# FFN seven-product block tiles: per-tile closures and split ring replaced by one software-pipelined loop with a fixed order on ScalarE and VectorE

A Trainium2 kernel in Tile, reviewed for correctness before it was run.

## The reference

~~~python
import jax, jax.numpy as jnp
from jax import lax
import numpy as np
D_MODEL = 1024
BATCH = 1
SEQ = 512
DEPTH = 2
CHUNK = 64
Q_BLOCK = 128
N_BRANCHES = 3
BRANCH_WIDTH = 512
SB_HEADS = 8
SB_HEAD_DIM = BRANCH_WIDTH // SB_HEADS
CONV_CHANNELS = BRANCH_WIDTH
CONV_WIDTH = 31
GLA_HEADS = 4
GLA_KEY_DIM = BRANCH_WIDTH // 2
GLA_VALUE_DIM = BRANCH_WIDTH
GLA_HEAD_K = GLA_KEY_DIM // GLA_HEADS
GLA_HEAD_V = GLA_VALUE_DIM // GLA_HEADS
GLA_GATE_RANK = 16
GLA_GATE_TAU = 16.0
D_FF = 2816
NORM_EPS = 1e-6
IN_WIDTHS = (
    BRANCH_WIDTH, BRANCH_WIDTH, BRANCH_WIDTH,
    2 * CONV_CHANNELS,
    GLA_KEY_DIM, GLA_KEY_DIM, GLA_VALUE_DIM,
    GLA_VALUE_DIM,
    GLA_GATE_RANK,
    N_BRANCHES * D_MODEL,
)
IN_WIDTH = sum(IN_WIDTHS)
kernel_name = "hybrid_stickbreak_conformer_gla_trunk"
def rms_norm(x, g):
    xf = x.astype(jnp.float32)
    y = xf * lax.rsqrt(jnp.mean(xf * xf, axis=-1, keepdims=True) + NORM_EPS)
    return (y * g.astype(jnp.float32)).astype(x.dtype)
def swiglu_ffn(h, w_gate, w_up, w_down):
    return (jax.nn.silu(h @ w_gate) * (h @ w_up)) @ w_down
def stick_breaking_attention(q, k, v):
    b, nh, s, dh = q.shape
    nb = s // Q_BLOCK
    q_blocks = q.reshape(b, nh, nb, Q_BLOCK, dh).transpose(2, 0, 1, 3, 4)
    key_pos = jnp.arange(s)
    scale = dh ** -0.5
    def one_block(args):
        q_blk, blk = args
        z = jnp.einsum('bhqd,bhkd->bhqk', q_blk, k).astype(jnp.float32) * scale
        query_pos = blk * Q_BLOCK + jnp.arange(Q_BLOCK)
        earlier = key_pos[None, :] < query_pos[:, None]
        log_keep = jnp.where(earlier, jax.nn.log_sigmoid(-z), 0.0)
        log_stick = lax.cumsum(log_keep, axis=3, reverse=True) - log_keep
        w = jnp.where(earlier, jnp.exp(jax.nn.log_sigmoid(z) + log_stick), 0.0)
        return jnp.einsum('bhqk,bhkd->bhqd', w.astype(v.dtype), v)
    out = lax.map(one_block, (q_blocks, jnp.arange(nb)))
    return out.transpose(1, 2, 0, 3, 4).reshape(b, nh, s, dh)
def conformer_conv(u_glu, conv_w, conv_b, ln_g, ln_b):
    a, g = jnp.split(u_glu, 2, axis=-1)
    u = a * jax.nn.sigmoid(g)
    y = lax.conv_general_dilated(
        u, conv_w[:, None, :], window_strides=(1,),
        padding=[(CONV_WIDTH - 1, 0)],
        dimension_numbers=('NWC', 'WIO', 'NWC'),
        feature_group_count=CONV_CHANNELS) + conv_b
    yf = y.astype(jnp.float32)
    mu = jnp.mean(yf, axis=-1, keepdims=True)
    var = jnp.mean(jnp.square(yf - mu), axis=-1, keepdims=True)
    yn = (yf - mu) * lax.rsqrt(var + NORM_EPS) * ln_g.astype(jnp.float32) + ln_b.astype(jnp.float32)
    return jax.nn.silu(yn).astype(u.dtype)
def gla_chunked(q, k, v, log_alpha):
    b, s, nh, dk = q.shape
    dv = v.shape[-1]
    n = s // CHUNK
    def to_chunks(t):
        return t.reshape(b, n, CHUNK, nh, t.shape[-1]).transpose(1, 0, 2, 3, 4)
    la_c = to_chunks(log_alpha.astype(jnp.float32))
    decay_to_end = lax.cumsum(la_c, axis=2, reverse=True) - la_c
    chunk_decay = jnp.exp(jnp.sum(la_c, axis=2))
    k_dec = to_chunks(k).astype(jnp.float32) * jnp.exp(decay_to_end)
    q_c = to_chunks(q).astype(jnp.float32) * (dk ** -0.5)
    v_c = to_chunks(v).astype(jnp.float32)
    def step(state, xs):
        q_n, k_n, v_n, lam = xs
        state = lam[..., None] * state + jnp.einsum('bchk,bchv->bhkv', k_n, v_n)
        return state, jnp.einsum('bchk,bhkv->bchv', q_n, state)
    state0 = jnp.zeros((b, nh, dk, dv), jnp.float32)
    _, o = lax.scan(step, state0, (q_c, k_dec, v_c, chunk_decay))
    return o.transpose(1, 0, 2, 3, 4).reshape(b, s, nh, dv).astype(v.dtype)
def hybrid_mixer(h, w_in, conv_w, conv_b, conv_ln_g, conv_ln_b,
                 gla_w_alpha, gla_b_alpha, gla_norm_g, w_branch, w_out):
    b, s, _ = h.shape
    proj = h @ w_in
    offsets = [int(o) for o in np.cumsum(IN_WIDTHS)[:-1]]
    (sb_q, sb_k, sb_v, conv_in, gla_q, gla_k, gla_v, gla_r, gla_lr,
     gate_logits) = jnp.split(proj, offsets, axis=-1)
    def heads(t, nh):
        return t.reshape(b, s, nh, -1)
    sb_out = stick_breaking_attention(
        heads(sb_q, SB_HEADS).transpose(0, 2, 1, 3),
        heads(sb_k, SB_HEADS).transpose(0, 2, 1, 3),
        heads(sb_v, SB_HEADS).transpose(0, 2, 1, 3))
    sb_out = sb_out.transpose(0, 2, 1, 3).reshape(b, s, BRANCH_WIDTH)
    conv_out = conformer_conv(conv_in, conv_w, conv_b, conv_ln_g, conv_ln_b)
    log_alpha = jax.nn.log_sigmoid((gla_lr @ gla_w_alpha + gla_b_alpha).astype(jnp.float32)) / GLA_GATE_TAU
    gla_o = gla_chunked(heads(gla_q, GLA_HEADS), heads(gla_k, GLA_HEADS),
                        heads(gla_v, GLA_HEADS), heads(log_alpha, GLA_HEADS))
    gla_o = rms_norm(gla_o, gla_norm_g.reshape(GLA_HEADS, GLA_HEAD_V))
    gla_out = gla_o.reshape(b, s, GLA_VALUE_DIM) * jax.nn.silu(gla_r)
    branches = jnp.stack([sb_out, conv_out, gla_out], axis=2)
    branch_d = jnp.einsum('bsgw,gwd->bsgd', branches, w_branch)
    gates = jax.nn.sigmoid(gate_logits.reshape(b, s, N_BRANCHES, D_MODEL))
    merged = jnp.sum(gates * branch_d, axis=2)
    return merged @ w_out
def setup_inputs(seed: int = 0) -> dict:
    key = jax.random.key(seed)
    ks = jax.random.split(key, 20)
    def nrm(k, shape, scale):
        return jax.random.normal(k, shape, jnp.float32) * scale
    L, D = DEPTH, D_MODEL
    return {
        "x": nrm(ks[0], (BATCH, SEQ, D), 1.0),
        "norm_pre": 1.0 + nrm(ks[1], (L, 3, D), 0.05),
        "norm_post": 1.0 + nrm(ks[2], (L, 3, D), 0.05),
        "ffn1_w_gate": nrm(ks[3], (L, D, D_FF), D ** -0.5),
        "ffn1_w_up": nrm(ks[4], (L, D, D_FF), D ** -0.5),
        "ffn1_w_down": nrm(ks[5], (L, D_FF, D), D_FF ** -0.5),
        "ffn2_w_gate": nrm(ks[6], (L, D, D_FF), D ** -0.5),
        "ffn2_w_up": nrm(ks[7], (L, D, D_FF), D ** -0.5),
        "ffn2_w_down": nrm(ks[8], (L, D_FF, D), D_FF ** -0.5),
        "w_in": nrm(ks[9], (L, D, IN_WIDTH), D ** -0.5),
        "conv_w": nrm(ks[10], (L, CONV_WIDTH, CONV_CHANNELS), CONV_WIDTH ** -0.5),
        "conv_b": nrm(ks[11], (L, CONV_CHANNELS), 0.02),
        "conv_ln_g": 1.0 + nrm(ks[12], (L, CONV_CHANNELS), 0.05),
        "conv_ln_b": nrm(ks[13], (L, CONV_CHANNELS), 0.02),
        "gla_w_alpha": nrm(ks[14], (L, GLA_GATE_RANK, GLA_KEY_DIM), GLA_GATE_RANK ** -0.5),
        "gla_b_alpha": nrm(ks[15], (L, GLA_KEY_DIM), 0.02),
        "gla_norm_g": 1.0 + nrm(ks[16], (L, GLA_VALUE_DIM), 0.05),
        "w_branch": nrm(ks[17], (L, N_BRANCHES, BRANCH_WIDTH, D), BRANCH_WIDTH ** -0.5),
        "w_out": nrm(ks[18], (L, D, D), D ** -0.5),
    }
def reference(x, norm_pre, norm_post, ffn1_w_gate, ffn1_w_up, ffn1_w_down,
              ffn2_w_gate, ffn2_w_up, ffn2_w_down, w_in, conv_w, conv_b,
              conv_ln_g, conv_ln_b, gla_w_alpha, gla_b_alpha, gla_norm_g,
              w_branch, w_out):
    for l in range(DEPTH):
        h = rms_norm(x, norm_pre[l, 0])
        x = x + 0.5 * rms_norm(swiglu_ffn(h, ffn1_w_gate[l], ffn1_w_up[l], ffn1_w_down[l]), norm_post[l, 0])
        h = rms_norm(x, norm_pre[l, 1])
        m = hybrid_mixer(h, w_in[l], conv_w[l], conv_b[l], conv_ln_g[l], conv_ln_b[l],
                         gla_w_alpha[l], gla_b_alpha[l], gla_norm_g[l], w_branch[l], w_out[l])
        x = x + rms_norm(m, norm_post[l, 1])
        h = rms_norm(x, norm_pre[l, 2])
        x = x + 0.5 * rms_norm(swiglu_ffn(h, ffn2_w_gate[l], ffn2_w_up[l], ffn2_w_down[l]), norm_post[l, 2])
    return x
_drawn_inputs = setup_inputs
def setup_inputs(seed=0):
    import zlib
    import numpy as np
    out = dict(_drawn_inputs(seed))
    spreads = {}
    factors = {'conv_ln_b': 4.672, 'gla_b_alpha': 8.0}
    for name, (base, spread) in spreads.items():
        noise = np.random.default_rng([zlib.crc32(name.encode()), seed]).standard_normal(out[name].shape)
        drawn = base * np.exp(spread * noise) if base else spread * noise
        out[name] = __import__('jax').numpy.asarray(drawn.astype(out[name].dtype))
    for name, factor in factors.items():
        out[name] = (out[name] * factor).astype(out[name].dtype)
    return out
~~~

## The kernel before

This version passed the check below.

Parts that the change does not touch are left out, as marked.

~~~python
from contextlib import ExitStack
import concourse.bass as bass
import concourse.tile as tile
from concourse import mybir
from concourse.masks import make_identity
from concourse._compat import with_exitstack
F32 = mybir.dt.float32
F32R = mybir.dt.float32r
AF = mybir.ActivationFunctionType
ALU = mybir.AluOpType
P = 128
D = 1024
S = 512
NT = S // P
KC = D // P
DFF = 2816
NF = DFF // P
HALF = 512
EPS = 1e-6
HEADS = 8
DH = 64
TAPS = 31
TAIL = 4
SLOTS = {"t": 16, "b": 4, "q": 10, "s": 14}
BANKS = {"pa": 2, "pb": 6}
GH = 4
GDK = 64
GDV = 128
CHUNK = 64
NCH = S // CHUNK
RANK = 16
C_Q, C_K, C_V = 0, 512, 1024
C_A, C_G = 1536, 2048
C_GQ, C_GK, C_GV, C_GR, C_LR, C_GATE = 2560, 2816, 3072, 3584, 4096, 4112
# ... lines 35 to 44 left out
):
    nc = tc.nc
    L = norm_pre.shape[0]
    PSUM = bass.MemoryType.PSUM
    const = ctx.enter_context(tc.tile_pool(name="const", bufs=1))
    resid = ctx.enter_context(tc.tile_pool(name="resid", bufs=1))
    wp = ctx.enter_context(tc.tile_pool(name="wp", bufs=5))
    tp = ctx.enter_context(tc.tile_pool(name="tp", bufs=1))
    gp = ctx.enter_context(tc.tile_pool(name="gp", bufs=2))
    mp = ctx.enter_context(tc.tile_pool(name="mp", bufs=1))
    sm = ctx.enter_context(tc.tile_pool(name="sm", bufs=4))
    psp = ctx.enter_context(tc.tile_pool(name="psp", bufs=1, space=PSUM))
    def mm(*a, **k):
        tc.keep_in_program_order(nc.tensor.matmul(*a, **k))
    def transpose(*a):
        tc.keep_in_program_order(nc.tensor.transpose(*a))
    def slot(name, dt=F32, tag="t"):
        return tp.tile([P, 512], dt, tag=tag, name=name, bufs=SLOTS[tag])
    def bank(n, tag="pb"):
        return psp.tile([P, 512], F32, tag=tag, name=n, bufs=BANKS[tag])
    ident = const.tile([P, P], F32, name="ident")
    make_identity(nc, ident)
    mhalf = const.tile([P, 8], F32, name="mhalf")
    nc.vector.memset(mhalf, -0.5)
    junk = const.tile([P, 512], mybir.dt.bfloat16, name="junk")
    strict = const.tile([P, P], F32, name="strict")
    nc.vector.memset(strict, 0.0)
    for c in range(2):
        blk = strict[:, c * CHUNK:(c + 1) * CHUNK]
        r = slice(c * CHUNK, (c + 1) * CHUNK)
        nc.vector.memset(strict[r, r], 1.0 / 16.0)
    nc.gpsimd.affine_select(out=strict, in_=strict, pattern=[[-1, P]], compare_op=ALU.is_gt,
                            fill=0.0, base=0, channel_multiplier=1)
    indic = const.tile([P, 2], F32, name="indic")
# ... lines 79 to 81 left out
    xh = resid.tile([P, KC, S], F32R, name="xh")
    xl = resid.tile([P, KC, S], F32R, name="xl")
    x_sb = [resid.tile([P, D], F32, name=f"x{i}") for i in range(NT)]
    def load_x(i):
        nc.sync.dma_start(x_sb[i], x_in[0, i * P:(i + 1) * P, :])
    def split(hi, lo, src):
        nc.scalar.copy(hi, src)
        nc.vector.tensor_tensor(lo, src, hi.bitcast(F32), op=ALU.subtract)
    spare = []
    def load_raw(parts):
        if not spare:
            r = wp.tile([P, 5, 512], F32, tag="raw", name="raw", bufs=3)
            spare.extend(r[:, 2 * j:2 * j + 2].rearrange("p q c -> p (q c)") for j in range(2))
        raw = spare.pop(0)
        for view, src in parts:
            nc.sync.dma_start(view(raw), src)
        return raw
    def load_w(parts, n):
        raw = load_raw(parts)
        hi = wp.tile([P, 1024], F32R, tag="whi", name="whi")
        lo = wp.tile([P, 1024], F32R, tag="wlo", name="wlo")
        split(hi[:, :n], lo[:, :n], raw[:, :n])
        return hi, lo
    def load_cols(w2d, c0, width=P):
        kc = w2d.shape[0] // P
        n = kc * width
        hi, lo = load_w([(lambda r: r[:, :n].rearrange("p (k c) -> p k c", c=width),
                          w2d[:, c0:c0 + width].rearrange("(k p) c -> p k c", p=P))], n)
        v = lambda t: t[:, :n].rearrange("p (k c) -> p k c", c=width)
        return v(hi), v(lo)
    def mm_cols(ps, wh, wl, ks=range(KC)):
        for k in ks:
            mm(ps, wh[:, k, :], xh[:, k, :], start=(k == 0), stop=False)
            mm(ps, wh[:, k, :], xl[:, k, :], start=False, stop=False)
            mm(ps, wl[:, k, :], xh[:, k, :], start=False, stop=(k == KC - 1))
    def proj_cols(w2d, c0, name, tag="pb"):
        wh, wl = load_cols(w2d, c0)
        ps = bank(name, tag)
        mm_cols(ps, wh, wl)
        return ps
    def proj_halves(w2d, c0, name, tag):
        wh, wl = load_cols(w2d, c0)
        ps = bank(name, tag)
        h = KC // 2
        mm_cols(ps, wh, wl, range(0, h))
        yield None
        mm_cols(ps, wh, wl, range(h, KC))
        yield ps
    def load_kcols(w2d, c0, width):
        nk = 1024 // width
        v = lambda r: r.rearrange("p (k c) -> p k c", c=width)
        out_ = []
        for k0 in range(0, KC, nk):
            hi, lo = load_w([(v, w2d[k0 * P:(k0 + nk) * P, c0:c0 + width].rearrange("(k p) c -> p k c", p=P))], 1024)
            out_ += [(v(hi)[:, k], v(lo)[:, k]) for k in range(nk)]
        return out_
    def mm_tok(o, i, w, first=True, half=None):
        t = slice(i * P, (i + 1) * P)
        for k in range(KC):
            if half is not None and k == KC // 2:
                half()
            wh, wl = w[k]
            mm(o, xh[:, k, t], wh, start=(first and k == 0), stop=False, skip_group_check=True)
            mm(o, xh[:, k, t], wl, start=False, stop=False, skip_group_check=True)
            mm(o, xl[:, k, t], wh, start=False, stop=(k == KC - 1), skip_group_check=True)
    def load_g(row):
        g = gp.tile([P, D], F32, tag="g", name="g")
        nc.sync.dma_start(g, row.unsqueeze(0).broadcast_to([P, D]))
        return g
    def rsqrt_eps(dst, src, n):
        nc.gpsimd.tensor_scalar(src, src, EPS, None, op0=ALU.add)
        nc.gpsimd.tensor_tensor(dst, src, mhalf[:, :n], op=ALU.pow)
    def rms(srcs):
        ss = sm.tile([P, 2], F32, tag="ss", name="ss")
        for h in range(2):
            nc.scalar.activation(junk, srcs[h], AF.Square, scale=1.0 / 32.0, accum_out=ss[:, h:h + 1])
        ms = sm.tile([P, 1], F32, tag="ms", name="ms")
        nc.vector.tensor_scalar(ms, ss[:, 0:1], ss[:, 1:2], EPS, op0=ALU.add, op1=ALU.add)
        rs = sm.tile([P, 1], F32, tag="rs", name="rs")
        nc.gpsimd.tensor_tensor(rs, ms, mhalf[:, 0:1], op=ALU.pow)
        return rs
    HS = [slice(h * HALF, (h + 1) * HALF) for h in range(2)]
    def pre_norm(i, gB, pooled=(), forms=None):
        t = slice(i * P, (i + 1) * P)
        hns = [slot("hn", tag="b") for j in range(2)]
        for j in pooled:
            nc.gpsimd.tensor_tensor(hns[j], x_sb[i][:, HS[j]], gB[:, HS[j]], op=ALU.mult)
        rs = rms([x_sb[i][:, c] for c in HS])
        for j in range(2):
            if j in pooled:
                nc.scalar.mul(hns[j], hns[j], rs)
            else:
                nc.vector.scalar_tensor_tensor(hns[j], x_sb[i][:, HS[j]], rs, gB[:, HS[j]], op0=ALU.mult, op1=ALU.mult)
        def arrive():
            pts = []
            for j, hn in enumerate(hns):
                pt = bank("pt")
                for k in range(4):
                    transpose(pt[:, k * P:(k + 1) * P], hn[:, k * P:(k + 1) * P], ident)
                src = pt.rearrange("p (k t) -> p k t", t=P)
                split(xh[:, 4 * j:4 * j + 4, t], xl[:, 4 * j:4 * j + 4, t], src)
                pts.append(src)
            if forms is not None:
                forms.arrive(i, pts)
        return arrive
    def post_norm(i, banks, gB, factor):
        rs = rms(banks)
        tn = []
        for h in range(2):
            t = slot("tn", tag="s")
            nc.vector.scalar_tensor_tensor(t, banks[h], factor, gB[:, HS[h]], op0=ALU.mult, op1=ALU.mult)
            tn.append(t)
        for h in range(2):
            x = x_sb[i][:, HS[h]]
            nc.vector.scalar_tensor_tensor(x, tn[h], rs, x, op0=ALU.mult, op1=ALU.add)
    def out_proj(w2d, nk, stat, tail, finish, upcoming, early):
        banks = [[bank(f"o{i}{h}", "pb" if i < 3 else "pa") for h in range(2)] for i in range(NT)]
        def mms(i, h, k, sh, sl, wh, wl):
            t = slice(i * P, (i + 1) * P)
            st, en = (k == 0), (k == nk - 1)
            mm(banks[i][h], sh[:, t], wh[:, HS[h]], start=st, stop=False)
            mm(banks[i][h], sh[:, t], wl[:, HS[h]], start=False, stop=False)
            mm(banks[i][h], sl[:, t], wh[:, HS[h]], start=False, stop=en)
        ld = lambda k: load_w([(lambda r: r, w2d[k * P:(k + 1) * P, :])], 1024)
        for k in range(nk - tail):
            wh, wl = ld(k)
            sh, sl = stat(k)
            for i in range(NT):
                for h in range(2):
                    mms(i, h, k, sh, sl, wh, wl)
        rest = [(k, ld(k), stat(k)) for k in range(nk - tail, nk)]
        for i in range(NT - 1):
            for h in range(2):
                for k, (wh, wl), (sh, sl) in rest:
                    mms(i, h, k, sh, sl, wh, wl)
            finish(i, banks[i])
        for n, (k, (wh, wl), (sh, sl)) in enumerate(rest):
            for h in range(2):
                mms(NT - 1, h, k, sh, sl, wh, wl)
            if upcoming and n == tail // 2 - 2:
                upcoming[0]()
        w = early() if early is not None else None
        finish(NT - 1, banks[NT - 1])
        return w
    class Forms:
        def __init__(self):
            self.first = []
            self.raw = None
            self.parts = {}
        def arrive(self, i, pts):
            if i < 2:
                row = [slot("xr").rearrange("p (k t) -> p k t", t=P) for src in pts]
                for r, src in zip(row, pts):
                    nc.scalar.copy(r, src)
                self.first.append(row)
                return
            if self.raw is None:
                self.raw = {n: [slot(n).rearrange("p (k t) -> p k t", k=2) for c in range(2)]
                            for n in ("T1", "T2", "T3", "T4")}
            first = self.first[i - 2]
            tok = slice((i - 2) * P, (i - 1) * P)
            for c in range(2):
                k = slice(2 * c, 2 * c + 2)
                t1, t2 = (self.raw[n][c][:, :, tok] for n in ("T1", "T2"))
                nc.vector.tensor_tensor(t1, first[0][:, k], pts[0][:, k], op=ALU.subtract)
                nc.vector.scalar_tensor_tensor(t2, t1, -1.0, pts[1][:, k], op0=ALU.mult, op1=ALU.subtract)
                for j, n in enumerate(("T3", "T4")):
                    nc.vector.tensor_tensor(self.raw[n][c][:, :, tok], t2, first[j][:, k], op=ALU.add)
        def finish(self):
            for n, tag in (("T3", "s"), ("T2", "s"), ("T1", "s"), ("T4", "b")):
                hi = [slot(n + "h", F32R, tag).rearrange("p (k t) -> p k t", k=2) for c in range(2)]
                lo = [slot(n + "l", F32R, tag).rearrange("p (k t) -> p k t", k=2) for c in range(2)]
                for c in range(2):
                    split(hi[c], lo[c], self.raw[n][c])
                self.parts[n] = [(hi[k // 2][:, k % 2], lo[k // 2][:, k % 2]) for k in range(4)]
            for n, k0, t0 in (("B11", 0, 0), ("B21", 4, 0), ("B22", 4, 256)):
                self.parts[n] = [(xh[:, k0 + k, t0:t0 + 256], xl[:, k0 + k, t0:t0 + 256]) for k in range(4)]
    class Ring:
        def __init__(self):
            self.n = 0
        def put(self, src):
            two = len(src.shape) == 3
            if self.n % 2 == 0:
                self.hi, self.lo = (wp.tile([P, 1024], F32R, tag=t, name=t).rearrange("p (f c) -> p f c", f=2)
                                    for t in ("whi", "wlo"))
            h = self.n % 2
            assert not (two and h)
            self.n += 2 if two else 1
            f = slice(0, 2) if two else slice(h, h + 1)
            src = src if two else src.unsqueeze(1)
            for j in range(f.start, f.stop):
                nc.scalar.copy(self.hi[:, j], src[:, j - f.start])
            nc.vector.tensor_tensor(self.lo[:, f], src, self.hi[:, f].bitcast(F32), op=ALU.subtract)
            v = lambda t: t.rearrange("p (k c) -> p k c", c=P)
            r = [(v(self.hi[:, j]), v(self.lo[:, j])) for j in range(f.start, f.stop)]
            return r if two else r[0]
    H0, H1 = slice(0, 256), slice(256, 512)
    def unit(w0, w1, c0, forms, ring, h, before):
        r = wp.tile([P, 5, 512], F32, tag="raw", name="raw", bufs=3)
        for w, q0 in ((w0, 0), (w1, 1)):
            for j in range(2):
                nc.sync.dma_start(r[:, q0 + 2 * j].rearrange("p (k c) -> p k c", c=P),
                                  w[j * 512:(j + 1) * 512, c0:c0 + P].rearrange("(k p) c -> p k c", p=P))
        add = lambda o, a, b: nc.vector.tensor_tensor(o, a, b, op=ALU.add)
        add(r[:, 4], r[:, 1], r[:, 3])
        add(r[:, 1], r[:, 1], r[:, 0])
        A, B, C = bank("A"), bank("B"), bank("C")
        def product(w, n, ps, first):
            wh, wl = w
            for k, (fh, fl) in enumerate(forms.parts[n]):
                for j, (a, b) in enumerate(((wh, fh), (wh, fl), (wl, fh))):
                    mm(ps[:, H0], a[:, k], b, start=(first and k == 0 and j == 0), stop=False, skip_group_check=True)
        cp = gp.tile([P, D], F32, tag="g", name="cp")
        p1, p7, u2, u4 = (cp[:, j * 256:(j + 1) * 256] for j in range(4))
        put = ring.put
        even = ring.n % 2 == 0
        if even:
            a11, s3 = put(r[:, 0:2])
            add(r[:, 0], r[:, 4], r[:, 0])
            s2, a12 = put(r[:, 0:3:2])
        else:
            a11 = put(r[:, 0])
            add(r[:, 0], r[:, 4], r[:, 0])
            s2, s3 = put(r[:, 0:2])
        product(a11, "B11", A, True)
        nc.scalar.copy(p1, A[:, H0])
        if even:
            add(r[:, 2], r[:, 2], r[:, 0])
            a22, s1 = put(r[:, 3:5])
        else:
            a12, s1 = put(r[:, 2:5:2])
            add(r[:, 2], r[:, 2], r[:, 0])
        product(s3, "T3", C, True)
        nc.scalar.copy(p7, C[:, H0])
        product(s2, "T2", A, False)
        nc.scalar.copy(u2, A[:, H0])
        if before is not None:
            before()
        if even:
            s4 = put(r[:, 2])
        else:
            s4, a22 = put(r[:, 2:4])
        product(a12, "B21", B, True)
        add(h[:, H0], B[:, H0], p1)
        product(s1, "T1", A, False)
        nc.scalar.copy(u4, A[:, H0])
        product(a22, "T4", C, False)
        nc.vector.tensor_tensor(u2, C[:, H0], u2, op=ALU.subtract)
        nc.vector.tensor_tensor(u4, p7, u4, op=ALU.subtract)
        product(s4, "B22", A, False)
        def after():
            nc.scalar.activation(h[:, H0], h[:, H0], AF.Silu)
            nc.scalar.activation(h[:, H1], A[:, H0], AF.Silu)
            nc.vector.tensor_tensor(h, cp[:, 512:1024], h, op=ALU.mult)
        return after
    def ffn_weights(wg, wu):
        return load_kcols(wg, 0, 256), load_kcols(wu, 0, 256)
    def mixer_weights(W):
        return load_kcols(W, C_V, 512)
    def ffn(wg, wu, wd, weights, forms, arrive, finish, upcoming, early, late, begin):
        if begin is None:
            wgt, wut = weights
        else:
            wgt = load_kcols(wg, 0, 256)
            begin(0)
            wut = load_kcols(wu, 0, 256)
            begin(1)
            arrive[0]()
        hk = []
        for i in range(NT):
            pf = bank("pf", "pb")
            mm_tok(pf[:, 0:256], i, wgt)
            if i + 1 < NT:
                arrive[i + 1]()
            mm_tok(pf[:, 256:512], i, wut, first=False)
            h = slot("ht", tag="s")
            nc.scalar.activation(h[:, 0:256], pf[:, 0:256], AF.Silu)
            nc.vector.tensor_tensor(h[:, 0:256], pf[:, 256:512], h[:, 0:256], op=ALU.mult)
            hk.append(h)
        hid = [None] * NF
        ring = Ring()
        def turn(f):
            pt = bank("pth", "pa")
            for i in range(NT):
                transpose(pt[:, i * P:(i + 1) * P], hk[i][:, f * P:(f + 1) * P], ident)
            hid[f] = slot("hid", tag="q")
            nc.scalar.copy(hid[f], pt)
        pg = proj_cols(wg, 2 * P, "pg")
        turn(0)
        turn(1)
        forms.finish()
        pu = proj_cols(wu, 2 * P, "pu")
        hid[2] = slot("hid")
        nc.scalar.activation(hid[2], pg, AF.Silu)
        nc.vector.tensor_tensor(hid[2], pu, hid[2], op=ALU.mult)
        spare.clear()
        last = None
        for f in range(3, NF):
            hid[f] = slot("hid", tag="t" if f < 18 else "q")
            last = unit(wg, wu, f * P, forms, ring, hid[f], last)
        last()
        late()
        def stat(f):
            sh, sl = slot("sh", F32R, "s"), slot("sl", F32R, "s")
            split(sh, sl, hid[f])
            return sh, sl
        return out_proj(wd, NF, stat, TAIL, finish, upcoming, early)
    def mixer(l, wv, arrive, finish, upcoming, early):
        W = w_in[l]
        NR = TAPS + 3
        cwr = mp.tile([P, 512], F32, tag="row", name="cwr")
        nc.sync.dma_start(cwr[0:TAPS], conv_w[l])
        nc.sync.dma_start(cwr[TAPS:TAPS + 1], conv_b[l].unsqueeze(0))
        nc.sync.dma_start(cwr[TAPS + 1:TAPS + 2], conv_ln_g[l].unsqueeze(0))
        nc.sync.dma_start(cwr[TAPS + 2:TAPS + 3], conv_ln_b[l].unsqueeze(0))
        wal = mp.tile([RANK + 1, 256], F32, tag="wal", name="wal")
        nc.sync.dma_start(wal[0:RANK], gla_w_alpha[l])
        nc.sync.dma_start(wal[RANK:RANK + 1], gla_b_alpha[l].unsqueeze(0))
        vcat = []
        for i in range(NT):
            pv = bank("pv", "pb")
            mm_tok(pv, i, wv, half=arrive[i + 1] if i + 1 < NT else None)
            row = []
            for j in range(2):
                v = slot("v", F32R).rearrange("p (h a d) -> p h a d", a=2, d=DH)
                split(v[:, :, 0, :], v[:, :, 1, :],
                      pv[:, j * 256:(j + 1) * 256].rearrange("p (h d) -> p h d", d=DH))
                row.append(v)
            vcat.append(row)
        cw = mp.tile([P, 4, NR], F32, tag="cw", name="cw")
        pc = bank("pc")
        for c in range(4):
            transpose(pc[:, c * NR:(c + 1) * NR], cwr[0:NR, c * P:(c + 1) * P], ident[:NR, :NR])
        nc.vector.tensor_copy(cw, pc[:, :4 * NR].rearrange("p (c r) -> p c r", r=NR))
        qk = {}
        def qk_pair(p, tag):
            for which, c0 in (("q", C_Q), ("k", C_K)):
                ps = None
                for ps in proj_halves(W, c0 + p * P, which, tag):
                    if ps is None:
                        yield
                for hh in range(2):
                    r = slice(hh * DH, (hh + 1) * DH)
                    if which == "q":
                        qs = slot("qs", F32R, "q")
                        nc.scalar.activation(qs[0:DH], ps[r], AF.Copy, scale=0.125)
                        nc.vector.scalar_tensor_tensor(qs[DH:P], ps[r], 0.125, qs[0:DH].bitcast(F32),
                                                       op0=ALU.mult, op1=ALU.subtract)
                        qk["q", 2 * p + hh] = qs
                    else:
                        kh, kl = slot("kh", F32R, "q"), slot("kl", F32R, "q")
                        nc.scalar.copy(kh[0:DH], ps[r])
                        nc.scalar.copy(kh[DH:P], ps[r])
                        nc.vector.tensor_tensor(kl[0:DH], ps[r], kh[0:DH].bitcast(F32), op=ALU.subtract)
                        nc.gpsimd.memset(kl[DH:P].bitcast(F32), 0.0)
                        qk["k", 2 * p + hh] = (kh, kl)
                yield
        later = mp.tile([P, 512], F32, tag="row", name="later")
# ... lines 440 to 444 left out
        GROUPS = ((0,), (1,), (2, 3))
        ROWS = ((3,), (2, 0), (1,))
        def att_scores(h):
# ... lines 448 to 450 left out
            for row in ROWS:
                z = bank("z")
                off = 0
                place = []
                for i in row:
                    n = (i + 1) * P
                    for w, m in enumerate((kh, kl)):
                        mm(z[:, off:off + n], qs[:, i * P:(i + 1) * P], m[:, 0:n],
                           start=(off == 0 and w == 0), stop=False, skip_group_check=True)
                    place.append((i, off, n))
                    off += n
# ... lines 462 to 465 left out
                for i, o, n in place:
# ... lines 467 to 469 left out
                    nc.gpsimd.memset(left[:, o + n - 1:o + n], 1.0)
                    back = lambda t, a, e: t[:, a:e][:, ::-1]
                    nc.vector.tensor_tensor_scan(
                        back(left, o, o + n - 1), back(keep, o + 1, o + n), back(later, 512 - n + 1, 512),
                        1.0, op0=ALU.mult, op1=ALU.max)
                    res[i] = (take, o)
                nc.vector.tensor_tensor(take[:, :off], take[:, :off], left[:, :off], op=ALU.mult)
            return res
        def att_split(a, off):
            sh, sl = slot("ash", F32R, "s"), slot("asl", F32R, "s")
            nc.scalar.copy(sh[:, :off], a[:, :off])
            nc.vector.tensor_tensor(sl[:, :off], a[:, :off], sh[:, :off].bitcast(F32), op=ALU.subtract)
            return sh, sl
        def att_weights(res):
            ws = []
            for grp in reversed(GROUPS):
                wt = bank("wt")
                off = 0
                cols = {}
# ... lines 489 to 494 left out
                ws.append((grp, cols, *att_split(wt, off)))
            return ws
        def att_values(h, ws):
            av = bank("av")
            first = True
            for grp, cols, wh, wl in ws:
                for kb in reversed(grp):
                    n = S - kb * P
                    src = slice(cols[kb], cols[kb] + n)
                    st = vcat[kb][h // 4][:, h % 4].rearrange("p a d -> p (a d)")
                    for m in (wh, wl):
                        mm(av[:, kb * P:], st, m[:, src], start=first,
                                         stop=False, skip_group_check=True)
                        first = False
            if sbT[h // 2] is None:
                sbT[h // 2] = slot("sbT", tag="b")
            dst = sbT[h // 2][(h % 2) * DH:(h % 2) * DH + DH]
            nc.scalar.copy(dst, av[DH:P])
            nc.vector.tensor_tensor(dst, av[0:DH], dst, op=ALU.add)
        ys = []
        taps = []
        def conv_in(c):
# ... lines 517 to 520 left out
            u = slot("u", tag="q")
            nc.vector.tensor_tensor(u, pa, sg, op=ALU.mult)
            y = slot("y")
            ys.append(y)
            tl = [(c, j, u, y) for j in range(TAPS - 1, -1, -1)]
            if c % 2:
# ... lines 527 to 531 left out
                while same or tl:
                    if tl:
                        taps.append(tl.pop(0))
                    if same:
                        taps.append(same.pop(0))
            else:
                taps.extend(tl)
        def conv_taps(n):
            for _ in range(min(n, len(taps))):
                c, j, u, y = taps.pop(0)
                back = TAPS - 1 - j
                if back == 0:
                    nc.vector.tensor_scalar(y, u, cw[:, c, j:j + 1], cw[:, c, TAPS:TAPS + 1],
                                            op0=ALU.mult, op1=ALU.add)
                else:
                    nc.vector.scalar_tensor_tensor(y[:, back:], u[:, :S - back], cw[:, c, j:j + 1], y[:, back:],
                                                   op0=ALU.mult, op1=ALU.add)
        lam = mp.tile([P, 2, NCH], F32, tag="lam", name="lam")
        gk, gm, gqT, gv = [], [], [], []
        n1 = 256 + RANK
        def gla_k_weights():
            wk = []
            for c0 in (0, 3, 6):
                nk = min(3, KC - c0)
                v = lambda r: r[:, :nk * n1].rearrange("p (k c) -> p k c", c=n1)
                rows = W[c0 * P:(c0 + nk) * P, :].rearrange("(k p) c -> p k c", p=P)
                hi, lo = load_w([(lambda r: v(r)[:, :, 0:256], rows[:, :, C_GK:C_GK + 256]),
                                 (lambda r: v(r)[:, :, 256:n1], rows[:, :, C_LR:C_LR + RANK])], nk * n1)
                wk += [(v(hi)[:, k], v(lo)[:, k]) for k in range(nk)]
            return wk
        def gla_k(wk):
            lrt = slot("lrt")
            for j in range(2):
                gk.append(slot("gk"))
            for i in range(NT):
                pk = bank("gk", "pa")
                mm_tok(pk[:, :n1], i, wk)
                nc.scalar.copy(gk[i // 2][:, (i % 2) * 256:(i % 2) * 256 + 256], pk[:, 0:256])
                nc.vector.tensor_copy(lrt[:, i * RANK:(i + 1) * RANK], pk[:, 256:n1])
                yield
            decay.append(gla_decay(lrt))
        decay = []
        def gla_decay(lrt):
            pl = bank("pl", "pa")
            for i in range(NT):
                transpose(pl[0:RANK, i * P:(i + 1) * P], lrt[:, i * RANK:(i + 1) * RANK], ident)
# ... lines 578 to 580 left out
            yield
            tc.keep_in_program_order(nc.scalar.preload_act_table_set("natural_log_exp_and_others"))
            for j in range(2):
                pa = bank("pal", "pa")
                for i in range(2):
                    mm(pa[:, i * 256:(i + 1) * 256],
                                     lrT[0:RANK + 1, (2 * j + i) * P:(2 * j + i + 1) * P], wal,
                                     start=(i == 0), stop=(i == 1), skip_group_check=True)
                r, a = slot("gr"), slot("ga")
                nc.vector.tensor_scalar(r, pa, 0.0, None, op0=ALU.min)
                nc.vector.scalar_tensor_tensor(a, r, 2.0, pa, op0=ALU.mult, op1=ALU.subtract)
                nc.scalar.activation(a, a, AF.Exp)
                nc.scalar.activation(a, a, AF.Ln, bias=1.0)
                m = slot("gm")
                nc.vector.tensor_tensor(m, r, a, op=ALU.subtract)
                gm.append(m)
            yield
            pm = bank("plam", "pa")
            for c in range(2):
                for i in range(NT):
                    mm(pm[:, (c * NT + i) * 2:(c * NT + i) * 2 + 2],
                                     gm[i // 2][:, (i % 2) * 256 + c * P:(i % 2) * 256 + (c + 1) * P], indic,
                                     start=(c == 0 and i == 0), stop=(c == 1 and i == NT - 1),
                                     skip_group_check=True)
            nc.scalar.activation(lam.rearrange("p c n -> p (c n)"), pm[:, 0:16], AF.Exp)
            for j in range(2):
                pd = bank("pd", "pa")
                mm(pd, strict, gm[j], start=True, stop=True)
                e = slot("ge")
                nc.scalar.activation(e, pd, AF.Exp)
                nc.vector.tensor_tensor(gk[j], gk[j], e, op=ALU.mult)
            yield
        def gla_q():
            for c in range(2):
                for ps in proj_halves(W, C_GQ + c * P, "gq", "pa"):
                    if ps is not None:
                        g = slot("gqT")
                        nc.scalar.mul(g, ps, 0.125)
                        gqT.append(g)
                    yield
        def gla_v(wv_):
            for i in range(NT):
                pv = bank("gv", "pa")
                mm_tok(pv, i, wv_)
                g = slot("gv")
                nc.scalar.copy(g, pv)
                gv.append(g)
                yield
        def chain():
# ... lines 630 to 645 left out
            for _ in range(NT):
                yield next(v_)
        tc.keep_in_program_order(nc.scalar.preload_act_table_set("sigmoid_and_others"))
        for _ in qk_pair(0, "pb"):
            pass
# ... lines 651 to 655 left out
        for h in range(HEADS):
            ahead = att_scores(h + 1) if h + 1 < HEADS else None
            ws = att_weights(res)
            res = ahead
            if res is None:
                for _ in fill:
                    pass
# ... lines 663 to 676 left out
        acc = [None] * KC
        def gate_branch(g, d, src, wb):
            pg = proj_cols(W, C_GATE + g * D + d * P, "gate")
            sg = slot("gs", tag="s")
            nc.scalar.activation(sg, pg, AF.Sigmoid)
            pb = bank("pb")
            wh, wl = wb
            for k in range(4):
                sh, sl = src[k]
                mm(pb, wh[:, k, :], sh, start=(k == 0), stop=False)
                mm(pb, wh[:, k, :], sl, start=False, stop=False)
                mm(pb, wl[:, k, :], sh, start=False, stop=(k == 3))
            return pb, sg
        def load_branch(g, d):
            wh, wl = load_cols(w_branch[l, g], d * P, 2 * P)
            return [(wh[:, :, c * P:(c + 1) * P], wl[:, :, c * P:(c + 1) * P]) for c in range(2)]
        def branch_split(tiles, tag):
            r = []
            for t in tiles:
                sh, sl = slot("brh", F32R, tag), slot("brl", F32R, tag)
                split(sh, sl, t)
                r.append((sh, sl))
            return r
        def gates(g, src, done):
            for d in range(0, KC, 2):
                wb = load_branch(g, d)
                for dd in (d, d + 1):
                    pb, sg = gate_branch(g, dd, src, wb[dd - d])
                    if acc[dd] is None:
                        acc[dd] = slot("acc", tag="q")
                        nc.vector.tensor_tensor(acc[dd], pb, sg, op=ALU.mult)
                    else:
                        nc.vector.tensor_tensor(sg, pb, sg, op=ALU.mult)
                        nc.gpsimd.tensor_tensor(acc[dd], acc[dd], sg, op=ALU.add)
                    if done is not None:
                        done(dd)
                    yield
        sb_gates = gates(0, branch_split(sbT, "s"), None)
        gnB = mp.tile([P, 512], F32, tag="row", name="gnB")
        nc.sync.dma_start(gnB, gla_norm_g[l].unsqueeze(0).broadcast_to([P, 512]))
        sgr = []
        def gla_gate(i):
            pr_ = bank("gr")
            mm_tok(pr_, i, wr)
            s_ = slot("sgr")
# ... lines 722 to 728 left out
        def gla_step(n, po, state):
# ... lines 730 to 738 left out
            st = mp.tile([P, 2, GDV], F32, tag="st", name="st", bufs=2)
# ... lines 740 to 756 left out
        def gla_norm(i, po):
            ms = sm.tile([P, GH], F32, tag="gms", name="gms")
# ... lines 759 to 762 left out
            rs = sm.tile([P, GH], F32, tag="grs", name="grs")
# ... lines 764 to 791 left out
        def ln_tokens(i):
# ... lines 793 to 796 left out
            bs = sm.tile([P, 6], F32, tag="bs", name="bs")
            nc.vector.bn_stats(bs, pt)
            mv = sm.tile([P, 2], F32, tag="mv", name="mv")
            nc.vector.bn_aggr(mv, bs)
            rs = sm.tile([P, 1], F32, tag="rs", name="rsc")
# ... lines 802 to 853 left out
    for idx, (l, s) in enumerate(subs):
# ... lines 855 to 863 left out
        ahead = forms
        def finish(i, banks, ahead=ahead):
            post_norm(i, banks, norms[0], 1.0 if s == 1 else 0.5)
            if len(norms) > 1:
# ... lines 868 to 884 left out
_INS = ["x", "norm_pre", "norm_post", "ffn1_w_gate", "ffn1_w_up", "ffn1_w_down",
# ... lines 886 to 888 left out
_OUTS = [((1, S, D), "float32")]
def kernel(**inputs):
# ... lines 891 to 897 left out
    for name in _INS:
        a = _np.ascontiguousarray(inputs[name])
        arrays[f"in_{name}_dram"] = a
        args.append(nc.dram_tensor(f"in_{name}_dram", a.shape, _mybir.dt.from_np(a.dtype), kind="ExternalInput").ap())
    for i, (shape, dtype) in enumerate(_OUTS):
        dt = _mybir.dt.from_np(_np.dtype(dtype))
        args.append(nc.dram_tensor(f"out_{i}_dram", shape, dt, kind="ExternalOutput").ap())
# ... lines 905 to 909 left out
~~~

## The change

The gate/up stage computes 19 of its 22 128-column FFN tiles (`range(3, NF)`) as a seven-product Strassen-Winograd multiplication of hi/lo-split fp32r operands. The change flattens the 19 tiles into one stream of 133 products. Weights are summed and split six products ahead of the matmuls, and each product's PSUM result is taken one product later. ScalarE and VectorE work is kept in program order, like the matmuls, so that PE is never left waiting for a late split.

~~~diff
--- before.py
+++ after.py
@@ -255,86 +255,111 @@
                     split(hi[c], lo[c], self.raw[n][c])
                 self.parts[n] = [(hi[k // 2][:, k % 2], lo[k // 2][:, k % 2]) for k in range(4)]
             for n, k0, t0 in (("B11", 0, 0), ("B21", 4, 0), ("B22", 4, 256)):
                 self.parts[n] = [(xh[:, k0 + k, t0:t0 + 256], xl[:, k0 + k, t0:t0 + 256]) for k in range(4)]
-    class Ring:
-        def __init__(self):
-            self.n = 0
-        def put(self, src):
-            two = len(src.shape) == 3
-            if self.n % 2 == 0:
-                self.hi, self.lo = (wp.tile([P, 1024], F32R, tag=t, name=t).rearrange("p (f c) -> p f c", f=2)
-                                    for t in ("whi", "wlo"))
-            h = self.n % 2
-            assert not (two and h)
-            self.n += 2 if two else 1
-            f = slice(0, 2) if two else slice(h, h + 1)
-            src = src if two else src.unsqueeze(1)
-            for j in range(f.start, f.stop):
-                nc.scalar.copy(self.hi[:, j], src[:, j - f.start])
-            nc.vector.tensor_tensor(self.lo[:, f], src, self.hi[:, f].bitcast(F32), op=ALU.subtract)
-            v = lambda t: t.rearrange("p (k c) -> p k c", c=P)
-            r = [(v(self.hi[:, j]), v(self.lo[:, j])) for j in range(f.start, f.stop)]
-            return r if two else r[0]
     H0, H1 = slice(0, 256), slice(256, 512)
-    def unit(w0, w1, c0, forms, ring, h, before):
-        r = wp.tile([P, 5, 512], F32, tag="raw", name="raw", bufs=3)
-        for w, q0 in ((w0, 0), (w1, 1)):
-            for j in range(2):
-                nc.sync.dma_start(r[:, q0 + 2 * j].rearrange("p (k c) -> p k c", c=P),
-                                  w[j * 512:(j + 1) * 512, c0:c0 + P].rearrange("(k p) c -> p k c", p=P))
-        add = lambda o, a, b: nc.vector.tensor_tensor(o, a, b, op=ALU.add)
-        add(r[:, 4], r[:, 1], r[:, 3])
-        add(r[:, 1], r[:, 1], r[:, 0])
-        A, B, C = bank("A"), bank("B"), bank("C")
-        def product(w, n, ps, first):
-            wh, wl = w
-            for k, (fh, fl) in enumerate(forms.parts[n]):
-                for j, (a, b) in enumerate(((wh, fh), (wh, fl), (wl, fh))):
-                    mm(ps[:, H0], a[:, k], b, start=(first and k == 0 and j == 0), stop=False, skip_group_check=True)
-        cp = gp.tile([P, D], F32, tag="g", name="cp")
-        p1, p7, u2, u4 = (cp[:, j * 256:(j + 1) * 256] for j in range(4))
-        put = ring.put
-        even = ring.n % 2 == 0
-        if even:
-            a11, s3 = put(r[:, 0:2])
-            add(r[:, 0], r[:, 4], r[:, 0])
-            s2, a12 = put(r[:, 0:3:2])
-        else:
-            a11 = put(r[:, 0])
-            add(r[:, 0], r[:, 4], r[:, 0])
-            s2, s3 = put(r[:, 0:2])
-        product(a11, "B11", A, True)
-        nc.scalar.copy(p1, A[:, H0])
-        if even:
-            add(r[:, 2], r[:, 2], r[:, 0])
-            a22, s1 = put(r[:, 3:5])
-        else:
-            a12, s1 = put(r[:, 2:5:2])
-            add(r[:, 2], r[:, 2], r[:, 0])
-        product(s3, "T3", C, True)
-        nc.scalar.copy(p7, C[:, H0])
-        product(s2, "T2", A, False)
-        nc.scalar.copy(u2, A[:, H0])
-        if before is not None:
-            before()
-        if even:
-            s4 = put(r[:, 2])
-        else:
-            s4, a22 = put(r[:, 2:4])
-        product(a12, "B21", B, True)
-        add(h[:, H0], B[:, H0], p1)
-        product(s1, "T1", A, False)
-        nc.scalar.copy(u4, A[:, H0])
-        product(a22, "T4", C, False)
-        nc.vector.tensor_tensor(u2, C[:, H0], u2, op=ALU.subtract)
-        nc.vector.tensor_tensor(u4, p7, u4, op=ALU.subtract)
-        product(s4, "B22", A, False)
-        def after():
-            nc.scalar.activation(h[:, H0], h[:, H0], AF.Silu)
-            nc.scalar.activation(h[:, H1], A[:, H0], AF.Silu)
-            nc.vector.tensor_tensor(h, cp[:, 512:1024], h, op=ALU.mult)
-        return after
+    PRODUCTS = (("B11", 0), ("T3", 2), ("T2", 0), ("B21", 1), ("T1", 0), ("T4", 2), ("B22", 0))
+    PLACES = (0, 1, 0, 2, 4, 3, 2)
+    AHEAD = 6
+    def block_tiles(w0, w1, fs, forms, hid):
+        pin = tc.keep_in_program_order
+        copy = lambda o, i: pin(nc.scalar.copy(o, i))
+        silu = lambda o, i: pin(nc.scalar.activation(o, i, AF.Silu))
+        tt = lambda o, a, b, op: pin(nc.vector.tensor_tensor(o, a, b, op=op))
+        add = lambda o, a, b: tt(o, a, b, ALU.add)
+        sub = lambda o, a, b: tt(o, a, b, ALU.subtract)
+        n = 7 * len(fs)
+        raw, banks, cps, ring = {}, {}, {}, {}
+        def load(u):
+            r = wp.tile([P, 5, 512], F32, tag="raw", name="raw", bufs=3)
+            for w, q0 in ((w0, 0), (w1, 1)):
+                for j in range(2):
+                    nc.sync.dma_start(r[:, q0 + 2 * j].rearrange("p (k c) -> p k c", c=P),
+                                      w[j * 512:(j + 1) * 512, fs[u] * P:(fs[u] + 1) * P]
+                                      .rearrange("(k p) c -> p k c", p=P))
+            raw[u] = r
+        def low(g0, g1):
+            hi, lo = ring[g0 // 2]
+            q0, q1 = PLACES[g0 % 7], PLACES[g1 % 7]
+            r, h = raw[g0 // 7], g0 % 2
+            if g0 == g1:
+                sub(lo[:, h], r[:, q0], hi[:, h].bitcast(F32))
+            elif q0 < q1:
+                sub(lo, r[:, q0:q1 + 1:q1 - q0], hi.bitcast(F32))
+            else:
+                sub(lo[:, ::-1], r[:, q1:q0 + 1:q0 - q1], hi[:, ::-1].bitcast(F32))
+        def prepare(g):
+            u, j = divmod(g, 7)
+            r = raw[u]
+            if j == 0:
+                add(r[:, 4], r[:, 1], r[:, 3])
+                add(r[:, 1], r[:, 1], r[:, 0])
+            if j == 2:
+                add(r[:, 0], r[:, 4], r[:, 0])
+            if j == 5:
+                add(r[:, 2], r[:, 2], r[:, 0])
+            if g % 2 == 0:
+                ring[g // 2] = [wp.tile([P, 1024], F32R, tag=t, name=t).rearrange("p (f c) -> p f c", f=2)
+                                for t in ("whi", "wlo")]
+            copy(ring[g // 2][0][:, g % 2], r[:, PLACES[j]])
+            if g % 2 and j:
+                low(g - 1, g)
+            elif g % 2 or j == 6:
+                low(g, g)
+        def product(g):
+            u, j = divmod(g, 7)
+            name, b = PRODUCTS[j]
+            if j == 0:
+                banks[u] = [bank(x) for x in "ABC"]
+                cps[u] = gp.tile([P, D], F32, tag="g", name="cp")
+            ps = banks[u][b][:, H0]
+            hi, lo = (t[:, g % 2].rearrange("p (k c) -> p k c", c=P) for t in ring[g // 2])
+            first = j in (0, 1, 3)
+            for k, (fh, fl) in enumerate(forms.parts[name]):
+                for m, (a, b_) in enumerate(((hi, fh), (hi, fl), (lo, fh))):
+                    mm(ps, a[:, k], b_, start=(first and k == 0 and m == 0), stop=False, skip_group_check=True)
+        def parts(u):
+            cp = cps[u]
+            return [cp[:, x * 256:(x + 1) * 256] for x in range(4)], hid[fs[u]], banks[u]
+        def taken(g):
+            u, j = divmod(g, 7)
+            (p1, p7, u2, u4), h, (A, B, C) = parts(u)
+            if j == 0:
+                copy(p1, A[:, H0])
+            if j == 1:
+                copy(p7, C[:, H0])
+            if j == 2:
+                copy(u2, A[:, H0])
+            if j == 4:
+                copy(u4, A[:, H0])
+            if j == 6:
+                silu(h[:, H0], h[:, H0])
+                silu(h[:, H1], A[:, H0])
+        def summed(g):
+            u, j = divmod(g, 7)
+            (p1, p7, u2, u4), h, (A, B, C) = parts(u)
+            if j == 3:
+                add(h[:, H0], B[:, H0], p1)
+            if j == 5:
+                sub(u2, C[:, H0], u2)
+                sub(u4, p7, u4)
+            if j == 6:
+                tt(h, cps[u][:, 512:1024], h, ALU.mult)
+        for g in range(-AHEAD, n + 1):
+            f = g + AHEAD
+            if f % 7 == 0 and f < n:
+                if f == 0:
+                    load(0)
+                if f // 7 + 1 < len(fs):
+                    load(f // 7 + 1)
+            if 0 < g:
+                taken(g - 1)
+            if 0 <= g < n:
+                product(g)
+            if f < n:
+                prepare(f)
+            if 0 < g:
+                summed(g - 1)
     def ffn_weights(wg, wu):
         return load_kcols(wg, 0, 256), load_kcols(wu, 0, 256)
     def mixer_weights(W):
         return load_kcols(W, C_V, 512)
@@ -358,9 +383,8 @@
             nc.scalar.activation(h[:, 0:256], pf[:, 0:256], AF.Silu)
             nc.vector.tensor_tensor(h[:, 0:256], pf[:, 256:512], h[:, 0:256], op=ALU.mult)
             hk.append(h)
         hid = [None] * NF
-        ring = Ring()
         def turn(f):
             pt = bank("pth", "pa")
             for i in range(NT):
                 transpose(pt[:, i * P:(i + 1) * P], hk[i][:, f * P:(f + 1) * P], ident)
@@ -374,13 +398,11 @@
         hid[2] = slot("hid")
         nc.scalar.activation(hid[2], pg, AF.Silu)
         nc.vector.tensor_tensor(hid[2], pu, hid[2], op=ALU.mult)
         spare.clear()
-        last = None
         for f in range(3, NF):
             hid[f] = slot("hid", tag="t" if f < 18 else "q")
-            last = unit(wg, wu, f * P, forms, ring, hid[f], last)
-        last()
+        block_tiles(wg, wu, list(range(3, NF)), forms, hid)
         late()
         def stat(f):
             sh, sl = slot("sh", F32R, "s"), slot("sl", F32R, "s")
             split(sh, sl, hid[f])
~~~

## The check

The check is the build for the chip, then a run in the instruction-level simulator with its race detector on. The run must end, and the outputs must be finite and agree with the reference within bounds. The ways it can end:

A. it passes
B. a data race: two accesses to the same memory (SBUF, PSUM or DRAM) that nothing orders, a PSUM bank conflict among them
C. a semaphore race: a wait that different increments can meet, or an increment or clear that is not ordered with a wait and can change what the wait sees
D. deadlock or hang: instructions wait on each other for ever, whether the build finds the cycle, the simulator stops, or the run times out
E. NaN or inf turns up in an output or on the way
F. wrong values: finite, but they differ from the reference by more than the check allows
G. a read of memory that was never written or still holds another tile's data, or an access out of bounds
H. the build refuses the kernel: no space, an operand or instruction that the hardware rules do not allow, or a check of the builder such as low-precision accumulation
I. the chip stops the program with an error

## The review, before the run

The arithmetic is checked first. `PLACES = (0, 1, 0, 2, 4, 3, 2)` with `PRODUCTS` gives a11·B11→A, s3·T3→C, s2·T2→A, a12·B21→B, s1·T1→A, a22·T4→C, s4·B22→A. These are the old operands, banks and order. `first = j in (0, 1, 3)` sets `start` once for each of A, C and B. They are three separate tiles, so no start clears another group's bits: the Trainium skill's PSUM page limits the clear to one bank.

**In-place sums against deferred low parts.** This is the main hazard, because `low(g-1, g)` reads the raw block one step after the hi copy.
- Even tiles pair (0,1), (2,3), (4,5) and single 6. `r0` changes at j=2, after `low(0,1)` at j=1. `r2` changes at j=5, after `low(2,3)`. `low(4,5)` reads places 4 and 3, which the j=5 add leaves alone.
- Odd tiles have single 0, then (1,2), (3,4), (5,6). `low(0)` runs at j=0, before `r0` changes. `low(1,2)` reads `r1` and the new `r0`. `low(3,4)` precedes the add into `r2`. `low(5,6)` reads `r3` and the new `r2`.
- No pair crosses tiles: odd g with j=0 and even g with j=6 each take the single branch. The last product, g=132, is even with j=6, so its low part is written.

**Reversed slices.** Pairs (4,3), (1,0) and (3,2) use `lo[:, ::-1]` against `r[:, q1:q0+1:q0-q1]`. For (4,3), lo1 = r3−hi1 and lo0 = r4−hi0, which is right. The step is −512 over two blocks inside the tile. Negative steps are already used in the scan (`[:, ::-1]`), and the bitcast keeps the element size. A negative step in a middle dimension of `tensor_tensor` is new, so this place deserves the least trust.

**Slots, in program order.**
- `whi`/`wlo`, 5 each: at `prepare(g+6)` the pairs g//2 to (g+6)//2 are live, which is 4.
- `raw`, 3: `load(u+1)` is issued at f=7u, after the last read of tile u−1, so two are live. `spare.clear()` drops the older halves.
- `pb`, 6 banks: A of tile u is read by `silu(h[:, H1], A[:, H0])` before the next tile's first product. B and C were read earlier, so at most two tiles' banks are needed.
- `g`, 2: `cps[u]` is first written after product 0 has run. Tile u−1's final multiply is in the iteration of that product, so two suffice. `late()` still follows the block.
- `hid`: all tiles are created before the loop, but slots come at first write (`add(h[:, H0], ...)`), in tile order. hid[2..17] fill exactly 16 `t` slots, as before.

Program order is feasible for every tag and the pins follow program order, so they add no backward edge and no slot deadlock.

**PSUM reads inside a group.**
- p1 is taken before product 2 writes A.
- p7 is taken before product 5 writes C.
- u2 is taken before product 4, and u4 before product 6.
- C is read at j=5 while PE writes A, a different bank.
- B is written only by product 3.

The framework sees every pair in the right program order and emits the waits.

**Same-engine dependencies.** The skill's VectorE page says queue order alone does not make a read-after-write safe. The pin could matter only if it replaced a data dependency. The one adjacent direct case is the last tile's `sub(u4, ...)` followed by the final multiply. Nothing suggests that a scheduling edge removes a tracked one.

**Loop ends.** g runs from −6 to 133. Prepare is guarded by `f < n`, product by `0 <= g < n`, and taken and summed cover products 0 to 132. `load(f // 7 + 1)` is guarded at 19 tiles. All four quarters of `cp` and both halves of `h` are written before they are read.

**Numerics.** The values, rounding steps and accumulation order are those of the version that passed. Tile shapes are unchanged, so space is too.

Chances: A 86%, B 3%, C 1%, D 3%, E 0.5%, F 2%, G 1%, H 3%, I 0.5%.

Forecast: A.

## The result

The version passed the check. It also gave the right result on a Trainium2 chip.

## Why

The version passed, so this explains why the riskiest places hold. No run with a part left out is shown, so the argument is from the code. The slips below are not run.

**Sums made in place.** The low half of an operand is formed from the raw block after the hi copy, so the block must not change in between.
- Even tile: `low` covers pairs (0,1), (2,3), (4,5), then 6 alone. Block 0 changes at j=2 by `add(r[:, 0], r[:, 4], r[:, 0])`, after the pair (0,1) at j=1. Block 2 changes at j=5, after the pair (2,3).
- Odd tile: 0 alone, then (1,2), (3,4), (5,6). The lone `low` at j=0 precedes the change of block 0. The pair (3,4) precedes the change of block 2.
- Had `low(0,1)` come after the j=2 sum, the low half of a11 would have been s2 minus hi(a11): finite and wrong.

**Pairs across tiles.** Seven is odd, so g=6 and g=7 share one ring pair but belong to different raw tiles. `if g % 2 and j:` keeps them apart. Without `and j`, `low(6, 7)` would have taken the low part of product 7 from `raw[0]` while its hi part came from `raw[1]`. Without `or j == 6`, products such as 6 and 132 would have met a low half that their own tile never wrote.

**Reversed pairs.** For places (4,3), (1,0) and (3,2) the ascending raw slice starts with the later product's block. `lo[:, ::-1]` and `hi[:, ::-1]` match it: for (4,3), lo1 = r3 − hi1 and lo0 = r4 − hi0. The build and the run accepted the negative middle step.

**PSUM results.** A is written by products 0, 2, 4 and 6, and C by 1 and 5. `taken(g - 1)` stands before `product(g)`, so p1 leaves A before product 2 adds to it, u2 before 4 and u4 before 6. These three copies have one product to spare; a copy placed two products further on than now would hold the next product's sum as well. B and C are read in `summed` while PE writes A, another bank.

**Slots, in code order.**
- `whi`/`wlo` have 5 each. With `AHEAD = 6`, at an even f the live pairs are g//2 to g//2+3, four including the new one. With 10 ahead there would be six, the oldest still held for product g+1, which comes later in the code.
- `raw` has 3. `load(u+1)` is issued at f=7u, after the last `low` of tile u−1, so two are live.
- `pb` has 6 banks. All reads of a tile's A, B and C come before the next tile's first product, so two sets of three suffice.
- `cp` has 2 slots. The last multiply of tile u−1 stands in the iteration of product 0 of tile u, and p1 of tile u is first written one iteration later.
- `hid`: hid[2] to hid[17] are 16 tiles for 16 `t` slots, first written in tile order.

**Pins.** Every order pinned on ScalarE and VectorE is the code order. In that order each wait is for work placed earlier, so the pins close no cycle.

**Numerics.** Operands, start flags and order of accumulation are those of the version that passed before.

**Not settled.** Nothing shown gives a time, so whether PE waits less is unknown. No run shows whether the pins are needed, or which waits the scheduler emitted. Lines left out, such as the bodies behind `late` and `early`, are not judged here.

## On a chip

The Trainium skill's page "VectorE: DVE Perf Modes" reports stale reads between neighbouring VectorE instructions when no semaphore stands between them. In the even tile's `add(r[:, 1], ...)` and `low`, the hi copy on ScalarE lies between the two by data dependency, which rests on the code. The chip run did give the right result, but how many runs that was is not shown.

## The review in hindsight

The forecast was right. The deciding step was the walk over both parities: "`r0` changes at j=2, after `low(0,1)` at j=1" and "No pair crosses tiles". Together with the slot counts it closed the two new hazards, in-place sums and run-ahead.

One statement is inaccurate: "The one adjacent direct case is the last tile's `sub(u4, ...)` followed by the final multiply." In every even tile `add(r[:, 1], r[:, 1], r[:, 0])` is the last VectorE instruction before `low(0,1)`, which reads block 1. `add(r[:, 0], r[:, 4], r[:, 0])` is the last VectorE instruction before `low(2,3)` in every even tile and before `low(1,2)` in every odd tile; both read block 0. These are neighbouring read-after-writes too. Listing the VectorE calls of `prepare` for both parities would have shown them.

They are safe for a reason the review does not give: `low` also reads the hi half, and `copy(ring[g // 2][0][:, g % 2], r[:, PLACES[j]])` on ScalarE can make it only after the sum. The last tile's pair has no such detour and rests on the tracked dependency, as the review said.

Calling the reversed middle dimension the least trusted place was reasonable; the build and both runs accepted it.

## What to carry to other kernels

When a loop over tiles is flattened into one stream with run-ahead, walk one tile of each parity and check every in-place update against the last deferred read of the old value. Count live slots at the deepest point of the run-ahead, and ask of each pinned instruction whether all it waits for stands earlier in the code. List neighbouring dependent VectorE instructions as well: the Trainium skill says queue order alone does not make them safe, so name the wait or the other engine's step that does.
